# A change to a kernel

A Trainium2 kernel in raw Bass. Each change is traced through the code before it is run; then its result is given, and at the end why.

## The inputs

From the reference program:

~~~python
D_MODEL = 1024
BATCH = 1
SEQ = 256
DEPTH = 2
DEC_BATCH = 8
DEC_SEQ = 1
PAST_LEN = 2048
PAGE_SIZE = 128
N_EVEN = (DEPTH + 1) // 2
N_ODD = DEPTH // 2
MIX_A = D_MODEL // 2
MIX_B = D_MODEL - MIX_A
HG_HEAD_DIM = 128
HG_HEADS = MIX_A // HG_HEAD_DIM
GDN_HEAD_DIM = 128
GDN_HEADS = MIX_B // GDN_HEAD_DIM
GDN_CONV = 4
POOL_WINDOWS = (2, 4, 8, 16)
POOL_GROUPS = len(POOL_WINDOWS)
POOL_GROUP_DIM = D_MODEL // POOL_GROUPS
POOL_BUF = max(POOL_WINDOWS) - 1
D_FF = ((8 * D_MODEL // 3 + 127) // 128) * 128
IN_EVEN = 4 * MIX_A + 4 * MIX_B + 2 * GDN_HEADS
HG_CHUNK = 32
GDN_CHUNK = 64
EPS = 1e-6
kernel_name = 'hybrid_hgrn2_gdn_pool_decoder_step'
~~~

The reference program's inputs, by name, type and shape:

~~~text
x_prompt: float32 [1, 256, 1024]
x_sample: float32 [8, 1, 1024]
state_hgrn: float32 [1, 8, 4, 128, 128]
state_gdn: float32 [1, 8, 4, 128, 128]
state_gdn_conv: float32 [1, 8, 3, 1536]
state_pool: float32 [1, 8, 15, 1024]
hgrn_lb: float32 [1, 512]
w_in_even: float32 [1, 1024, 4104]
hgrn_norm_w: float32 [1, 128]
gdn_conv_w: float32 [1, 4, 1536]
gdn_a_log: float32 [1, 4]
gdn_dt_bias: float32 [1, 4]
gdn_norm_w: float32 [1, 128]
w_out_even: float32 [1, 1024, 1024]
pool_w_in: float32 [1, 1024, 1024]
pool_w_group: float32 [1, 4, 256, 256]
pool_scale: float32 [1, 1024]
norm_ffn1: float32 [2, 1024]
ffn1_w_gate: float32 [2, 1024, 2816]
ffn1_w_up: float32 [2, 1024, 2816]
ffn1_w_down: float32 [2, 2816, 1024]
norm_mix: float32 [2, 1024]
norm_ffn2: float32 [2, 1024]
ffn2_w_gate: float32 [2, 1024, 2816]
ffn2_w_up: float32 [2, 1024, 2816]
ffn2_w_down: float32 [2, 2816, 1024]
final_norm: float32 [1024]
~~~

## The kernel

This version passes the check below. Parts that the changes do not touch are left out, as marked.

~~~python
from contextlib import ExitStack
import numpy as np
import concourse.bass as bass
from concourse import mybir
F32 = mybir.dt.float32
F32R = mybir.dt.float32r
BF16 = mybir.dt.bfloat16
U16 = mybir.dt.uint16
ALU = mybir.AluOpType
ACT = mybir.ActivationFunctionType
P = 128
EPS = 1e-6
PROMPT, NSAMP = 256, 8
TOK = PROMPT + NSAMP
CH = PROMPT // P
D, DFF = 1024, 2816
KD, KF = D // P, DFF // P
BLK = 256
# ... lines 19 to 21 left out
CONV = 4
CT = 3 * MIX // P
# ... lines 24 to 33 left out
READ = {2: 4, 4: 6, 5: 7}
# ... lines 35 to 48 left out
C_NORM, C_SCALE, C_CONV, C_HGN, C_GDN, NPAR = 0, 56, 64, 112, 113, 114
def build(nc, A, O_):
# ... lines 51 to 57 left out
    with ctx:
# ... lines 59 to 67 left out
        hn = sb("hn", [P, KD, TOK])
        rstd = sb("rstd", [P, TOK])
        ident = sb("ident", [P, P])
        mean_w = sb("mean_w", [P, P])
# ... lines 72 to 75 left out
        par = sb("par", [P, NPAR])
        eps = sb("eps", [P, 1])
# ... lines 78 to 93 left out
        XH = sb("XH", [P, KD * TOK])
        XL = sb("XL", [P, KD * TOK])
        HS1, HS2, KP, TP = XL[:, 0:512], XL[:, 512:1024], XL[:, 1024:1536], XL[:, 1536:2048]
        PT = sb("PT", [P, 32, TOK])
# ... lines 98 to 104 left out
        rinv = sb("rinv", [P, 2])
        rsam = sb("rsam", [P, NSAMP])
# ... lines 107 to 128 left out
        PTf = PT[:, :, :].rearrange("p a b -> p (a b)")
        QP, KS = PTf[:, 16 * TOK:16 * TOK + 1024], PTf[:, 16 * TOK + 1024:16 * TOK + 2048]
        ATT = PTf[:, 16 * TOK + 2048:16 * TOK + 3072].rearrange("p (i n) -> p i n", n=P)
        hnf = hn[:, :, :].rearrange("p a b -> p (a b)")
        QG, TOTS = hnf[:, 0:1024], hnf[:, 1024:2048]
        HVT = PTf[:, 0:1024].rearrange("p (i n) -> p i n", n=P)
        HKT = PTf[:, 1024:2048].rearrange("p (i n) -> p i n", n=P)
        GG = sb("GG", [P, 4, TOK])
        SBUFS = sb("SBUFS", [P, 2, NSAMP, P])
        def SV(j):
# ... lines 139 to 141 left out
            if j in (4, 5):
                return XH[:, (j - 4) * 1024:(j - 3) * 1024].rearrange("p (b n) -> p b n", n=P)
# ... lines 144 to 153 left out
        VM = sb("VM", [96, NSAMP, P], F32R)
        WV = sb("WV", [P, 5, 32])
        CB = sb("CB", [P, CT, 24])
        SMALL = sb("SMALL", [P, 384])
        cnt = sb("cnt", [P, 4, 16])
        GB = XVK[0:8, :, :].rearrange("p i n -> p (i n)")[:, 0:8 * TOK].rearrange("p (a t) -> p a t", a=8)
        PBUFT = SBUFS[:, :, :, :].rearrange("p a b n -> p (a b n)")[:, 0:KD * NSAMP * PBUF]
        ps = ctx.enter_context(nc.psum_tensor("ps", [P, 8, 512], F32))
# ... lines 162 to 167 left out
        (hi_done, lo_done, used, silu_done, prod_done, ahi_done, alo_done, res_done,
         x_done, sq_done, ss_done, root_done, rstd_done, xwhi_done, xwlo_done,
         gate_done, sg_done, p_ready, const_done,
         pooled, dve_chain, act_chain, pool_chain) = [sem(n) for n in (
             "hi_done", "lo_done", "used", "silu_done", "prod_done", "ahi_done",
             "alo_done", "res_done", "x_done", "sq_done", "ss_done", "root_done", "rstd_done",
             "xwhi_done", "xwlo_done", "gate_done", "sg_done", "p_ready", "const_done", "pooled", "dve_chain",
             "act_chain", "pool_chain")]
        stage_sem = {}
        def st(name):
            if name not in stage_sem:
                stage_sem[name] = sem(name)
            return stage_sem[name]
        PROW = VN[:, 0:2, :].rearrange("p i n -> p (i n)")[:, 0:KD * 23]
        block = ctx.enter_context(nc.Block())
        rstd2 = rstd[:, :].unsqueeze(1).broadcast_to([P, 2, TOK])
        def group_w(half):
            return (DEC, AT)[half][:, :, :].rearrange("p a b -> p (a b)").rearrange("p (a n) -> p a n", n=256)
        def tile_of(n, z):
            return ORDER5[z] if n == 5 else z
        def parts(n):
            return (x_hi, x_lo) if n == 1 else (xw_hi, xw_lo)
        def banks_of(n, b):
            g = 4 * (b % 2) + (2 if n == 3 else 0)
# ... lines 192 to 197 stand in the diff
            return base if i is None else base + i * per
        def samples_stored(eng, bufs=range(6)):
            for r in bufs:
                eng.wait_ge(st(f"samp_out{r}"), 32 if r < 2 else 16)
        def mixer_space_free(eng):
# ... lines 203 to 207 left out
        def span(c):
            return slice(2 * P - 1, P - 1, -1) if c else slice(0, P)
        def tiles(a, l, side):
            return a.rearrange("p h (j two r) -> p h j two r", two=2, r=1 << l)[:, :, :, side, :]
        turned = [(slice(0, P), slice(0, P)), (slice(P, PROMPT), span(1)), (slice(PROMPT, TOK), slice(PROMPT, TOK))]
        def conv_acc(c):
            return (DEC, AT, VN)[c // 4][:, :, :].rearrange("p a b -> p (a b)")[:, c % 4 * PROMPT:(c % 4 + 1) * PROMPT]
# ... lines 215 to 222 left out
        def level_views(keys, l):
            half = 1 << l
            n = 512 // half
# ... lines 226 to 231 left out
            else:
                t = total(l - 1)
                out = both(KS[:, 0:512], 512 + half, l) if keys else both(QG[:, half:half + 512], 512 - half, l)
                by = bass.AP(t.tensor, t.offset + y, [list(t.ap[0]), [n + s, 2], [2, n // 2], [0, half]])
# ... lines 236 to 241 left out
        def _(sp):
            def load(s, src, i=None):
                if s >= RAW:
                    sp.wait_ge(lo_done, v(s - RAW + 1, i, 8))
                sp.dma_start(raw[:, s % RAW, :], src).then_inc(raw_in[s % RAW], 16)
            def half_block(w, b, half):
                return w[(2 * b + half) * P:(2 * b + half + 1) * P, :]
            def ffn(n):
                s0 = S_FFN[n]
                wg, wu, wd = FFN_W[n]
                if n == 0:
                    for q, w in enumerate((wg, wu)):
                        sp.dma_start(raw[:, q, 0:512], half_block(w, 0, 0)[:, 0:512]).then_inc(st(f"raw_half{q}"), 16)
                    inputs(2)
                    for q, w in enumerate((wg, wu)):
                        sp.dma_start(raw[:, q, 512:SLOT], half_block(w, 0, 0)[:, 512:SLOT]).then_inc(raw_in[q], 16)
# ... lines 258 to 265 left out
                with sp.Fori(0, NB // 2) as i:
# ... lines 267 to 272 left out
                with sp.Fori(0, (KF - 6) // 8) as i:
                    for q in range(8):
                        load(s1 + 6 + q, wd[bass.ds(i * (8 * P) + (6 + q) * P, P), :], i)
            def inputs(z):
                sp.dma_start(x[:, z:z + 2, :], x_t[z * (P // 2):(z + 2) * (P // 2), 0:2 * TOK].rearrange("p (k t) -> p k t", k=2))\
# ... lines 278 to 280 left out
            for n, b in enumerate(PROJ):
                for half in range(2):
                    load(S_PROJ + 2 * n + half, half_block(w_in[0], b, half))
            for q, (n, half) in enumerate(WO):
                load(S_WOUT + q, half_block(w_out[0], n, half))
            ffn(1)
            ffn(2)
            for q in range(8):
# ... lines 289 to 298 stand in the diff
            A = nc.scalar
            def slots(lo, hi):
                for q in range(lo, hi):
                    tick(S_PROJ + q)
            def tap0(c0):
                act.wait_ge(p_ready, c0 // 2 + 2 if c0 == 8 else (2 if c0 == 4 else 4))
                for c in range(c0, c0 + 4):
                    w = C_CONV + (CONV - 1) * CT + c
                    ins = A.activation(conv_acc(c), PT[:, 16 + c, 0:PROMPT], ACT.Identity, scale=par[:, w:w + 1])
# ... lines 308 to 316 left out
            link(A.activation(GB[:, 3, :], GB[:, 1, :], ACT.Exp, scale=-1.0))
            slots(7, 8)
            A.activation(ab8[:, 2:3], ab8[:, 1:2], ACT.Exp)
            A.activation(GB[:, 4, :], GB[:, 3, :], ACT.Ln, bias=1.0).then_inc(st("gate_act"), 1)
# ... lines 321 to 325 left out
            for g in range(2):
                for c in range(CH):
                    A.activation(C[:, 4 * g:4 * g + 4, c * P:(c + 1) * P], conv_sums(g, c), ACT.Silu)
            A.activation(C[:, 0:8, PROMPT:TOK], C[:, 0:8, PROMPT:TOK], ACT.Silu).then_inc(st("conv_silu"), 1)
# ... lines 330 to 333 left out
            A.activation(hn[:, :, :], C[:, 0:8, :], ACT.Square).then_inc(st("norm_sq"), 1)
# ... lines 335 to 344 left out
            A.activation(SMALL[:, 48:56], SMALL[:, 40:48], ACT.Exp, scale=-1.0).then_inc(st("ebt"), 1)
# ... lines 346 to 348 left out
            A.activation(RN[:, 0:HALF], ps[:, 7, 0:HALF], ACT.Sqrt, bias=eps[:, 0:1]).then_inc(st("norm_root"), 1)
            slots(18, 22)
            act.wait_ge(st("conv"), 2)
            for c in range(CH):
                A.activation(C[:, 8:12, c * P:(c + 1) * P], conv_sums(2, c), ACT.Silu)
            A.activation(C[:, 8:12, PROMPT:TOK], C[:, 8:12, PROMPT:TOK], ACT.Silu).then_inc(st("conv_silu"), 1)
            def decay_state(j):
                act.wait_ge(st(f"samp_in{j if j < 6 else j - 6}"), 16 if j < 6 else 32)
                h = j % 4
                for b in range(NSAMP):
                    col = SMALL[:, 96 + 8 * h + b:97 + 8 * h + b] if j < 4 else GG[:, h, PROMPT + b:PROMPT + b + 1]
                    ins = A.activation(SV(j)[:, b, :], SV(j)[:, b, :], ACT.Identity, scale=col)
# ... lines 361 to 369 left out
            qpv, ksv = [a.rearrange("p (c h t) -> p c h t", c=CH, h=4) for a in (QP, KS)]
            for to, tok in turned:
# ... lines 372 to 410 left out
            for l in range(1, LEVELS):
# ... lines 412 to 433 left out
                if l == 1:
                    act.wait_ge(st("kv3"), 1)
                    A.copy(KVH[:, 0, :], SMALL[:, 192:224])
                    A.copy(KVH[:, 1, :].rearrange("p (h b) -> p h b", h=4), PT[:, 8:12, PROMPT:TOK])\
                        .then_inc(st("kv_hi"), 1)
                if l == LEVELS - 1:
# ... lines 440 to 444 left out
                    A.activation(PT[:, 12:16, :], PT[:, 12:16, :], ACT.Identity, scale=par[:, C_HGN:C_HGN + 1])
                    A.activation(PT[:, 28:32, :], PT[:, 28:32, :], ACT.Identity, scale=par[:, C_GDN:C_GDN + 1])\
# ... lines 447 to 457 left out
            A.activation(RN2[0:1, 0:1], eps[0:1, 0:1], ACT.Sqrt)
            act.wait_ge(st("ho_mm"), 1)
            act.wait_ge(st("norm_ss"), 1)
            A.activation(hn[:, 0:4, 0:PROMPT], psC.rearrange("p (h c) t -> p h (c t)", h=4), ACT.Square)
            act.wait_ge(st("so"), 2)
            A.activation(hn[:, 0:4, PROMPT:TOK], O[:, 0:4, PROMPT:TOK], ACT.Square).then_inc(st("norm_sq"), 1)
            act.wait_ge(st("norm_ss"), 2)
            act.wait_ge(st("qk_n"), 2)
            A.activation(RN[:, 0:HALF], ps[:, 2, 0:HALF], ACT.Sqrt, bias=eps[:, 0:1], scale=1.0 / DH).then_inc(st("norm_root"), 1)
# ... lines 467 to 473 left out
            for c in range(CH):
                A.activation(hn[:, 4:8, c * P:(c + 1) * P], psA[:, 4 * c:4 * c + 4, :], ACT.Square)
            A.activation(hn[:, 4:8, PROMPT:TOK], O[:, 4:8, PROMPT:TOK], ACT.Square).then_inc(st("norm_sq"), 1)
            round_o(range(2, 4))
            act.wait_ge(st("norm_ss"), 3)
            A.activation(RN2[:, 0:HALF], ps[:, 6, 0:HALF], ACT.Sqrt, bias=eps[:, 0:1], scale=1.0 / DH).then_inc(st("norm_root"), 1)
# ... lines 480 to 492 left out
            for q in range(4, 8):
                tick(S_PIN + q)
            norm(5, range(4))
            tick(S_FFN[3])
            norm(5, range(4, KD))
# ... lines 498 to 503 stand in the diff
                act.wait_ge(act_chain, chain[0])
            def tick(s, i=None):
                w = s + LEAD
                if w >= TOTAL:
                    return
# ... lines 509 to 512 left out
            def square(n, z, d):
                if n:
                    act.wait_ge(x_done, 8 * (n - 1) + z + 1)
                nc.scalar.activation(hn[:, d, :], x[:, d, :], ACT.Square).then_inc(sq_done, 1)
            def scaled(n, d):
                out = parts(n)[0][:, d, :] if n < 6 else XH[:, d * TOK:(d + 1) * TOK]
                nc.scalar.activation(out, x[:, d, :], ACT.Identity,
                                     scale=par[:, 8 * n + d:8 * n + d + 1]).then_inc(xwhi_done, 1)
            def norm(n, tiles=range(KD)):
                if tiles[0] == 0:
# ... lines 523 to 529 stand in the diff
                        act.wait_ge(x_done, 8 * (n - 1) + z + 1)
                        scaled(n, d)
                        square(n, z, d)
            def root(n):
                act.wait_ge(ss_done, n + 1)
                nc.scalar.activation(rstd[:, :], ps[:, sum_bank(n), 0:TOK], ACT.Sqrt, bias=eps[:, 0:1]).then_inc(root_done, 1)
            def ffn(n):
# ... lines 537 to 546 left out
                def blk(b, i=None):
# ... lines 548 to 552 left out
                    elif n in (1, 2):
# ... lines 554 to 597 left out
            act.dma_start(par[:, :], params[:, 0:NPAR]).then_inc(st("par_in"), 16)
            act.wait_ge(const_done, 2)
            nc.scalar.activation(seed[:, :], eps[:, 0:1], ACT.Sqrt)
# ... lines 601 to 604 left out
            def quarter(s, y):
                nc.scalar.copy(w_hi[:, s, y * BLK:(y + 1) * BLK], raw[:, s, y * BLK:(y + 1) * BLK])\
# ... lines 607 to 633 left out
            scaled(0, 7)
            square(0, 3, 3)
            ffn(0)
            even_scalar(act, tick, link, norm, root)
            mixer_space_free(act)
            ffn(1)
# ... lines 640 to 655 stand in the diff
            left = [0]
            def evacuate(n):
                while left[0] <= n:
                    evac(left[0])
                    left[0] += 1
            def slots(lo, hi):
# ... lines 662 to 665 left out
            def tap(c0, j):
                back = CONV - 1 - j
                for c in range(c0, c0 + 4):
                    w = C_CONV + j * CT + c
                    acc = conv_acc(c)[:, back:PROMPT]
                    ins = V.scalar_tensor_tensor(acc, PT[:, 16 + c, 0:PROMPT - back], par[:, w:w + 1], acc, ALU.mult,
                                                 ALU.add)
                return ins
            def evac(n):
                dve.wait_ge(used, S_PROJ + 2 * n + 2)
                b, z = PROJ[n], proj_bank(n)
                for to, tok in turned if b in (4, 5) else [(slice(0, TOK), slice(0, TOK))]:
                    ins = V.tensor_tensor(PT[:, 2 * b:2 * b + 2, to], ps[:, z:z + 2, tok], rstd2[:, :, tok], ALU.mult)
# ... lines 679 to 683 left out
            V.tensor_tensor(WAB[:, :, 0:8], WAB[:, :, 0:8], par[:, 8:16].unsqueeze(2).broadcast_to([P, KD, 8]), ALU.mult)\
# ... lines 685 to 694 left out
            for to, tok in turned:
                ins = V.tensor_copy(GB[:, 7, to], ps[0:8, 7, tok])
            link(ins)
            V.tensor_scalar(GB[:, 0, :], GB[:, 7, :], ab8[:, 0:1], None, ALU.add).then_inc(st("gate_rows"), 1)
# ... lines 699 to 706 left out
            link(V.tensor_tensor(GB[:, 2, :], GB[:, 2, :], GB[:, 4, :], ALU.add))
# ... lines 708 to 719 left out
            def wall(j):
                return par[:, C_CONV + j * CT:C_CONV + (j + 1) * CT].unsqueeze(2).broadcast_to([P, CT, NSAMP])
            cs = C[:, :, PROMPT:TOK]
            hist = CB[:, :, :].rearrange("p c (b r) -> p c b r", r=CONV - 1)
            tmp = SMALL[:, 256:256 + CT * NSAMP].rearrange("p (c b) -> p c b", c=CT)
            link(V.tensor_tensor(cs, PT[:, 16:28, PROMPT:TOK], wall(CONV - 1), ALU.mult))
            for j in range(CONV - 1):
                link(V.tensor_tensor(tmp, hist[:, :, :, j], wall(j), ALU.mult))
                ins = V.tensor_tensor(cs, cs, tmp, ALU.add)
# ... lines 729 to 790 left out
            V.tensor_tensor(AT[:, 0:4, :], AT[:, 0:4, :], AT[:, 4:8, :], ALU.add).then_inc(st("gdn_in"), 1)
# ... lines 792 to 866 left out
            V.tensor_tensor(*[a.rearrange("p (c h t) -> p c h t", c=CH, h=4) for a in (QG, QP)],
                            GG[:, :, 0:PROMPT].rearrange("p h (c t) -> p c h t", c=CH), ALU.mult).then_inc(st("hg_q"), 1)
# ... lines 869 to 896 left out
            def new_state(j):
# ... lines 898 to 902 left out
                V.tensor_tensor(SV(j), SV(j), psD, ALU.add).then_inc(st("samp_new"), 1)
# ... lines 904 to 955 left out
            V.tensor_tensor(O[:, 4:8, smp], hb(rdq), hb(WV[:, 2, :]), ALU.add).then_inc(st("so"), 1)
            V.tensor_tensor(O[:, 0:4, smp], hb(SMALL[:, 256:288]), hb(WV[:, 4, :]), ALU.add).then_inc(st("so"), 1)
# ... lines 958 to 974 left out
            V.tensor_tensor(HS2, HS2, ps[:, 3, :], ALU.add).then_inc(st("hs2"), 1)
# ... lines 976 to 982 left out
            def factors(y):
                f = (RN, RN2)[y][:, 0:HALF]
                dve.wait_ge(st("norm_root"), y + 2)
                V.reciprocal(f, f).then_inc(st("norm_r"), 1)
# ... lines 987 to 1005 left out
            V.tensor_tensor(S2[:, :, :], S2[:, :, :], psB[:, 4:8, :], ALU.add).then_inc(st("s2"), 1)
# ... lines 1007 to 1034 left out
        def odd_vector(dve, tick, link, residual, root_inverse):
            V = nc.vector
            W = PAD + TOK
            up = PTf[:, 0:KD * W].rearrange("p (k t) -> p k t", k=KD)
            wa = PTf[:, KD * W:2 * KD * W].rearrange("p (k t) -> p k t", k=KD)
            wb = PTf[:, 2 * KD * W:3 * KD * W].rearrange("p (k t) -> p k t", k=KD)
            dve.wait_ge(x_done, 8 * 4)
# ... lines 1042 to 1045 left out
            end = PAD + PROMPT
            for m, gi in enumerate(GROUPS):
                pair, w = slice(2 * gi, 2 * gi + 2), WINDOWS[gi]
# ... lines 1049 to 1054 left out
                u, us = up[:, pair, PAD:PAD + PROMPT], up[:, pair, PAD + PROMPT:]
                out = hn[:, pair, :]
# ... lines 1057 to 1059 left out
                if gi == 0:
                    V.memset(out[:, :, 0:1], 0.0)
                    V.tensor_tensor(out[:, :, 1:PROMPT], u[:, :, 0:PROMPT - 1], u[:, :, 1:PROMPT], ALU.subtract)
                    V.scalar_tensor_tensor(out[:, :, PROMPT:TOK], us, -1.0, hs, ALU.mult, ALU.add)\
                        .then_inc(st("pool_d"), 1)
                    continue
                src, dst = up, wa
                for step in range(gi + 1):
                    back = 1 << step
                    lo = 2 * back - 1
                    link(V.tensor_tensor(dst[:, pair, lo:end], src[:, pair, lo:end], src[:, pair, lo - back:end - back],
                                         ALU.add))
                    src, dst = dst, (wb if dst is wa else wa)
                win = src[:, pair, PAD:PAD + PROMPT]
                first = V.tensor_tensor(win[:, :, 0:16], win[:, :, 0:16], cnt[:, gi, :].unsqueeze(1).broadcast_to([P, 2, 16]), ALU.mult)
                V.scalar_tensor_tensor(out[:, :, PROMPT:TOK], us, 1.0 / w - 1.0, hs, ALU.mult, ALU.add)
                link(first)
                V.scalar_tensor_tensor(out[:, :, 0:PROMPT], win, 1.0 / w, u, ALU.mult, ALU.subtract).then_inc(st("pool_d"), 1)
                if m < 2:
                    tick(S_PIN + 2 * m + 3)
            for some in (range(4), range(4, 8)):
                residual(par[:, C_SCALE:C_SCALE + 8], lambda d: (st("group_done"), GROUPS.index(d // 2) + 1), 5, some)
# ... lines 1082 to 1084 left out
        def _(dve):
            chain = [0]
            def link(ins):
                chain[0] += 1
                ins.then_inc(dve_chain, 1)
                dve.wait_ge(dve_chain, chain[0])
# ... lines 1091 to 1093 left out
                    return
                dve.wait_ge(hi_done, v(w + 1, i, 8))
                nc.vector.tensor_tensor(w_lo[:, w % SPL, :], raw[:, w % RAW, :],
                                        w_hi[:, w % SPL, :].bitcast(F32), ALU.subtract).then_inc(lo_done, 1)
            def residual(scale, ended, n=None, tiles=range(KD)):
                for z in tiles:
# ... lines 1100 to 1105 stand in the diff
                        weighted(n, z - 1)
                if n is not None and n < 6:
                    weighted(n, tiles[-1])
            def weighted(n, z):
                dve.wait_ge(xwhi_done, 8 * n + z + 1)
                d = tile_of(n, z)
                hi, lo = parts(n)
                nc.vector.scalar_tensor_tensor(lo[:, d, :], x[:, d, :], par[:, 8 * n + d:8 * n + d + 1],
                                               hi[:, d, :].bitcast(F32), ALU.mult, ALU.subtract)\
                    .then_inc(xwlo_done, 1)
            def root_inverse(n):
                dve.wait_ge(root_done, n + 1)
                nc.vector.reciprocal(rstd[:, :], rstd[:, :]).then_inc(rstd_done, 1)
                dve.wait_ge(rstd_done, n + 1)
# ... lines 1120 to 1190 left out
            def constants():
                dve.wait_ge(st("consts"), 1)
                link(nc.vector.tensor_tensor(fold[:, :], ident[:, 0:32], ident[:, 32:64], ALU.add))
                link(nc.vector.tensor_tensor(fold[:, :], fold[:, :], ident[:, 64:96], ALU.add))
                link(nc.vector.tensor_tensor(fold[:, :], fold[:, :], ident[:, 96:128], ALU.add))
                f3 = fold[0:96, :].rearrange("p (h b) -> p h b", h=4)
                nc.vector.tensor_tensor(headm[:, :], f3[:, :, 0], f3[:, :, 1], ALU.add)
                link(nc.vector.tensor_tensor(diagm[:, :], f3[:, 0, :], f3[:, 1, :], ALU.add))
                for b in range(2, NSAMP):
                    if b < 4:
                        nc.vector.tensor_tensor(diagm[:, :], diagm[:, :], f3[:, b, :], ALU.add)
                    ins = nc.vector.tensor_tensor(headm[:, :], headm[:, :], f3[:, :, b], ALU.add)
                    if b < NSAMP - 1:
                        link(ins)
                nc.vector.tensor_scalar(par[:, C_SCALE:C_SCALE + 2], par[:, C_SCALE:C_SCALE + 2], 1.0 / WINDOWS[0], None, ALU.mult)
# ... lines 1206 to 1210 left out
            nc.vector.memset(mean_w[:, :], 1.0 / D).then_inc(const_done, 1)
            nc.vector.memset(eps[:, :], EPS)
# ... lines 1213 to 1216 left out
            def quarter(s, y):
                dve.wait_ge(*((hi_done, s + 1) if y == 3 else (st("hi_part"), QUARTERS.index((s, y)) + 1)))
                nc.vector.tensor_tensor(w_lo[:, s, y * BLK:(y + 1) * BLK], raw[:, s, y * BLK:(y + 1) * BLK],
                                        w_hi[:, s, y * BLK:(y + 1) * BLK].bitcast(F32), ALU.subtract)\
# ... lines 1221 to 1242 left out
                quarter(3, y)
            ffn(0)
            even_vector(dve, tick, link, residual, weighted, root_inverse)
            mixer_space_free(dve)
            ffn(1)
# ... lines 1248 to 1267 stand in the diff
            for q in range(2):
                blk_slot(S_PROJ + 2 + q, q, 0)
            def slots(lo, hi):
                for q in range(lo, hi):
                    n = q // 2
                    if q == 30:
                        pe.wait_ge(st("inv_tc"), 1)
                    elif n >= 2 and q % 2 == 0:
# ... lines 1276 to 1303 left out
            for c in range(CH):
                ins = mm(ps[:, 6, 32 + 4 * c:36 + 4 * c], causal[:, c, :], gt[:, c, 0, 0:4], start=True, stop=True)
            ins.then_inc(st("cum_mm"), 1)
            for i, (c, h) in enumerate(ch):
                ins = mm(psA[:, i, :], gt[:, c, 0, h:h + 1].broadcast_to([P, P]), causal[:, c, :], start=True, stop=True)
# ... lines 1309 to 1312 left out
            for y in range(2):
                for i in range(2):
                    for h in range(4):
                        ins = mm(ps[32 * h:32 * h + 32, 7, 0:HALF], rows_of(2 * y + i),
                                 hn[:, 4 * y + h, i * HALF:(i + 1) * HALF], start=y + i == 0, stop=y + i == 2)
# ... lines 1318 to 1323 left out
            for y, t0 in ((0, 4), (1, 0)):
                if y:
                    pe.wait_ge(st("qk_n"), 1)
                for h in range(4):
                    rows = slice(32 * h, 32 * h + 32)
                    for i in range(2):
                        one = 32 * h + 4 * t0 + 8 * i
                        ins = mm(ps[:, 4 + h, i * HALF:(i + 1) * HALF], ident[rows, one:one + 1].broadcast_to([32, P]),
# ... lines 1332 to 1564 left out
        def odd_tensor(pe, mm, three, first_slots, xw_slot):
# ... lines 1566 to 1569 left out
            for q in range(2, 8):
                banks = (2 * (q // 2) + 2) % 8
                if banks == sum_bank(4) and q % 2 == 0:
                    pe.wait_ge(root_done, 5)
                elif q % 2 == 0:
                    pe.wait_ge(x_done, 8 * 3 + banks + 2)
# ... lines 1576 to 1585 left out
        def _(pe):
# ... lines 1587 to 1594 left out
            def blk_slot(s, half, banks, i=None, k_wait=None, hi=x_hi, lo=x_lo, order=range(KD)):
# ... lines 1596 to 1608 left out
            def norm(n):
                alone = range(POOLED[n], KD)
                for z in alone:
                    pe.wait_ge(sq_done, 8 * n + z + 1)
                    mm(ps[:, sum_bank(n), 0:TOK], mean_w[:, :], hn[:, tile_of(n, z), :], start=z == alone[0], stop=False)
                pe.wait_ge(pooled, n + 1)
                mm(ps[:, sum_bank(n), 0:TOK], mean_w[:, :], hn[:, tile_of(n, 0), :], start=not alone, stop=True)\
                    .then_inc(ss_done, 1)
            def first_slots(s, banks, n):
                pe.wait_ge(x_done, 8 * (n - 1) + banks + 2)
# ... lines 1619 to 1621 left out
            def opening():
                def quarters(s, bank, ks):
                    for k in ks:
# ... lines 1625 to 1628 left out
                        pe.wait_ge(xwhi_done, k + 1)
# ... lines 1630 to 1647 left out
                pe.wait_ge(root_done, 1)
# ... lines 1649 to 1651 left out
            def ffn(n):
                s0, b0, nn = S_FFN[n], NB * n, FFN_NORM[n]
                def blk(b, i=None):
                    s = s0 + 4 * (b - b0)
                    banks, up_banks = banks_of(n, b - b0)
                    if n == 3 and b == b0:
                        pe.wait_ge(prod_done, b)
                        pe.wait_ge(x_done, 8 * 4 + 2)
                        xw_slot(s, 0, banks, 5)
                        pe.wait_ge(x_done, 8 * 4 + 4)
# ... lines 1662 to 1673 left out
                    if b == b0:
                        pe.wait_ge(x_done, 8 * nn)
# ... lines 1676 to 1693 left out
                free, last = ((6, 7, 0, 1), range(2, 6)) if n == 3 else (range(4, 8), range(4))
# ... lines 1695 to 1697 left out
                down(0, last).then_inc(used, 1)
                down(1, last).then_inc(used, 1)
# ... lines 1700 to 1710 left out
            for _ in range(WARM):
                mm(ps[:, 0, 0:P], mean_w[:, :], mean_w[:, :], start=True, stop=True)
            ffn(0)
            even_tensor(pe, mm, three, blk_slot, first_slots, xw_slot)
            ffn(1)
            ffn(2)
            odd_tensor(pe, mm, three, first_slots, xw_slot)
# ... lines 1718 to 1747 stand in the diff
            n_chain = [0]
            def link(ins):
                n_chain[0] += 1
                ins.then_inc(pool_chain, 1)
                pool.wait_ge(pool_chain, n_chain[0])
            link(G.memset(ident[:, :], 0.0))
            G.affine_select(out=ident[:, :], in_=ident[:, :], compare_op=ALU.not_equal, fill=1.0, base=0,
                            pattern=[[-1, P]], channel_multiplier=1).then_inc(st("consts"), 1)
            link(G.memset(ab8[:, :], 0.0))
            pool.dma_start(ab8[0:4, 0:1], dt_bias.rearrange("a h -> h a")).then_inc(st("ab_in"), 16)
            pool.dma_start(ab8[0:4, 1:2], a_log.rearrange("a h -> h a")).then_inc(st("ab_in"), 16)
            link(G.memset(WAB[:, :, :], 0.0))
            pool.dma_start(WAB[:, :, 0:8], w_ab[:, :].rearrange("p (k n) -> p k n", n=8))\
                .then_inc(st("ab_in"), 16)
            def sum_squares(n):
                acc = hn[:, tile_of(n, 0), :]
                pool.wait_ge(sq_done, 8 * n + 1)
                for z in range(1, POOLED[n]):
                    pool.wait_ge(sq_done, 8 * n + z + 1)
                    ins = G.tensor_tensor(acc, acc, hn[:, tile_of(n, z), :], ALU.add)
                    if z < POOLED[n] - 1:
                        link(ins)
                ins.then_inc(pooled, 1)
            sum_squares(0)
            G.memset(causal[:, :, :], 1.0)
            link(G.memset(strict[:, :, :], 1.0))
            for c, d in ((0, 1), (1, -1)):
                G.affine_select(out=causal[:, c, :], in_=causal[:, c, :], compare_op=ALU.is_ge, fill=0.0, base=0,
                                pattern=[[d, P]], channel_multiplier=-d)
                G.affine_select(out=strict[:, c, :], in_=strict[:, c, :], compare_op=ALU.is_gt, fill=0.0, base=0,
                                pattern=[[d, P]], channel_multiplier=-d)
            G.memset(lvl[:, 0:2 * LEVELS, :], 0.0)
            link(G.tensor_copy(lvl[:, 2 * LEVELS, :], ident[:, :]))
            for l in range(LEVELS):
# ... lines 1782 to 1784 left out
                for m, side, lo, hi in ((l, 1, 0, h - 1), (LEVELS + l, 0, h, 2 * h - 1)):
                    part = lvl[:, m, :].rearrange("p (j two r) -> p j two r", two=2, r=h)[:, :, side, :]
                    link(G.memset(part, 1.0))
                    link(G.affine_select(out=part, in_=part, compare_op=ALU.is_ge, fill=0.0, base=-lo,
                                         pattern=pat, channel_multiplier=1))
                    link(G.affine_select(out=part, in_=part, compare_op=ALU.is_ge, fill=0.0, base=hi,
                                         pattern=neg, channel_multiplier=-1))
            link(G.memset(qscale[:, :], 1.0))
            for h in range(4):
                ins = G.memset(qscale[32 * h:32 * h + 16, :], DH ** -0.5)
# ... lines 1795 to 1815 left out
            link(G.memset(part_sel[:, :], 0.0))
            G.memset(part_sel[:, 24:32], 1.0).then_inc(st("consts"), 1)
            pool.wait_ge(st("consts"), 3)
            pool.wait_ge(x_done, 8)
            pool.wait_ge(used, S_PROJ + 3)
            load_state(2)
            G.memset(KTf[:, 128:256], 0.0).then_inc(st("qk_zero"), 1)
            G.memset(KTf[:, 768:896], 0.0).then_inc(st("qk_zero"), 1)
            pool.wait_ge(p_ready, 6)
            G.tensor_copy(CROW.rearrange("p (c r) -> p c r", c=CT), PT[:, 16:16 + CT, PROMPT - 3:TOK]).then_inc(st("crow"), 1)
# ... lines 1826 to 1828 left out
            for l in range(LEVELS):
                out = total(l)
                if l == 0:
                    gv = GG[:, :, 0:PROMPT].rearrange("p h (c j two) -> p c h j two", c=CH, two=2)
                    out, sides = out.rearrange("p (c h j) -> p c h j", c=CH, h=4), (gv[:, :, :, :, 0], gv[:, :, :, :, 1])
# ... lines 1834 to 1836 left out
                ins = G.tensor_tensor(out, *sides, ALU.mult)
# ... lines 1838 to 1843 left out
            for j in range(9):
                if 1 <= j < 8:
# ... lines 1846 to 1848 left out
                    G.tensor_tensor(*level_queries(j - 1), ALU.mult).then_inc(st("hg_lvl"), 1)
# ... lines 1850 to 1864 left out
            for half in range(2):
                pool.wait_ge(used, S_FFN[2] + 10 + 12 * half)
                pool.dma_start(group_w(half), pool_grp[0, 2 * half:2 * half + 2]
# ... lines 1868 to 1870 left out
            pool.dma_start(PBUFT, pool_hist[:, 0:KD * NSAMP * PBUF]).then_inc(st("pbuf_in"), 16)
            pool.wait_ge(st("pbuf_in"), 16)
            hist = PBUFT.rearrange("p (k b r) -> p k b r", k=KD, b=NSAMP)
            sums = SMALL[:, 64:128].rearrange("p (k b) -> p k b", k=KD)
            for gi, w in enumerate(WINDOWS):
                pair = slice(2 * gi, 2 * gi + 2)
                rows = [hist[:, pair, :, PBUF - 1 - t] for t in range(w - 1)]
                ins = G.tensor_copy(sums[:, pair, :], rows[0])
                for row in rows[1:]:
                    link(ins)
                    ins = G.tensor_tensor(sums[:, pair, :], sums[:, pair, :], row, ALU.add)
                if gi:
                    link(ins)
                    ins = G.tensor_scalar(sums[:, pair, :], sums[:, pair, :], 1.0 / w, None, ALU.mult)
            ins.then_inc(st("hist_sums"), 1)
            sum_squares(4)
            pool.wait_ge(st("pool_d"), 4)
            up = PTf[:, 0:KD * (PAD + TOK)].rearrange("p (k t) -> p k t", k=KD)
            G.tensor_copy(PROW.rearrange("p (k r) -> p k r", k=KD), up[:, :, PAD + PROMPT - PBUF:PAD + TOK]).then_inc(st("prow"), 1)
            pool.wait_ge(st("prow"), 1)
# ... lines 1891 to 1896 stand in the diff
        "ffn2_w_up", "ffn2_w_down"]
_BLOCKED = ["w_in_even", "w_out_even", "pool_w_in", "ffn1_w_gate", "ffn1_w_up", "ffn2_w_gate", "ffn2_w_up"]
_OUTS = [(1, PROMPT, D), (P, KD * NSAMP), (1, 1, HEADS, DH, DH), (1, 1, HEADS, DH, DH), (P, CT * (CONV - 1 + NSAMP)),
         (P, KD * (PBUF + NSAMP)), (1, NSAMP, HEADS, DH, DH), (1, NSAMP, HEADS, DH, DH), (1, NSAMP, CONV - 2, 3 * MIX),
         (1, NSAMP, PBUF - 1, D)]
def slots(w):
    return w.reshape(len(w), 2, 4, P, -1, BLK).transpose(0, 4, 1, 3, 2, 5).reshape(len(w), -1, SLOT)
def padded(a):
    return np.pad(a, ((0, 0), (0, -a.shape[1] % 64)))
def layout(inputs):
    out = {name: inputs[name] for name in _INS}
    w = inputs["w_in_even"]
    out["w_in_even"] = w[:, :, :16 * BLK]
# ... lines 1910 to 1917 left out
    out["conv_hist"] = padded(inputs["state_gdn_conv"][0].reshape(NSAMP * (CONV - 1), CT, P).transpose(2, 1, 0).reshape(P, -1))
    out["pool_hist"] = padded(inputs["state_pool"][0].reshape(NSAMP, PBUF, KD, P).transpose(3, 2, 0, 1).reshape(P, -1))
    out["w_gates"] = w[0, :, 16 * BLK:].reshape(KD, P, 8).transpose(1, 0, 2).reshape(P, KD * 8)
    return out
def gather(outs):
    outs[1] = rows_of(outs[1], KD)[:, None]
    conv, pooled = rows_of(outs[4], CT), rows_of(outs[5], KD)
    outs[4], outs[5] = conv[None, None, :CONV - 1], pooled[None, None, :PBUF]
    outs[8] = np.concatenate([outs[8], conv[None, CONV - 1:, None]], axis=2)
    outs[9] = np.concatenate([outs[9], pooled[None, PBUF:, None]], axis=2)
# ... lines 1928 to 1930 left out
def kernel(**inputs):
# ... lines 1932 to 1934 left out
    arrays, ins, outs = {}, [], []
# ... lines 1936 to 1939 left out
    for i, shape in enumerate(_OUTS):
        outs.append(nc.dram_tensor(f"out_{i}", shape, F32, kind="ExternalOutput").ap())
# ... lines 1942 to 1944 left out
~~~

## The check

Each version is built for the chip and then run in the instruction-level simulator with its race detector on. The run must end, and the outputs must be finite and agree with the reference within bounds. A version can fail by a data race, a semaphore race, a deadlock, NaN or inf, wrong values, a read of memory that it has not written, or a refusal by the build. The simulator fills memory that was never written with NaN and refuses most reads of bytes that still belong to an earlier tile.

## Change 1, to the kernel above

~~~diff
--- before.py
+++ after.py
@@ -192,6 +192,8 @@
             return g, (g + 2) % 8
         def proj_bank(n):
             return 4 if n == 15 else 2 * ((n + 1) % 2)
+        def out_bank(c, d):
+            return (2 + d // 2, (6, 7, 2, 3)[d // 2])[c]
         def sum_bank(n):
             return SUMB[n]
         def v(base, i, per):
@@ -289,10 +291,11 @@
                 load(S_PIN + q, half_block(pool_in[0], 3 - q // 2, q % 2))
             ffn(3)
             for c, half in ((0, 0), (0, 1), (1, 0)):
-                sp.wait_ge(st(f"y_ok{half}"), c + 1)
+                sp.wait_ge(st("y_ok0"), 2 * c + half + 1)
+                sp.wait_ge(st("y_ok1"), 2 * c + half + 1)
                 sp.dma_start(y_prompt[0, c * P:(c + 1) * P, half * 512:(half + 1) * 512],
                              PTf[:, c * D + half * 512:c * D + half * 512 + 512]).then_inc(st("y_out"), 16)
-            sp.wait_ge(st("y_ok1"), 3)
+            sp.wait_ge(st("y_sam"), 1)
             sp.dma_start(y_sample[:, :], PTf[:, 2 * D:2 * D + KD * NSAMP]).then_inc(st("y_out"), 16)
             sp.wait_ge(st("y_out"), 16 * 5)
         def even_scalar(act, tick, link, norm, root):
@@ -498,6 +501,8 @@
         @block.scalar
         def _(act):
             chain = [0]
+            LAST = ((slice(0, P), (st("x_last"), 1), st("sq_last"), st("scaled_last")),
+                    (slice(P, TOK), (x_done, 8 * 6), sq_done, xwhi_done))
             def link(ins):
                 chain[0] += 1
                 ins.then_inc(act_chain, 1)
@@ -523,7 +528,13 @@
                     nc.scalar.activation(seed[:, :], eps[:, 0:1], ACT.Sqrt)
                 for z in tiles:
                     d = tile_of(n, z)
-                    if n == 6:
+                    if (n, z) == (6, KD - 1):
+                        for part, ready, squared, out in LAST:
+                            act.wait_ge(*ready)
+                            nc.scalar.activation(hn[:, d, part], x[:, d, part], ACT.Square).then_inc(squared, 1)
+                            nc.scalar.activation(XH[:, d * TOK:(d + 1) * TOK][:, part], x[:, d, part], ACT.Identity,
+                                                 scale=par[:, 8 * n + d:8 * n + d + 1]).then_inc(out, 1)
+                    elif n == 6:
                         square(n, z, d)
                         scaled(n, d)
                     else:
@@ -640,16 +651,23 @@
             ffn(2)
             odd_scalar(act, tick, norm, root)
             ffn(3)
-            act.wait_ge(ss_done, 7)
-            nc.scalar.activation(rinv[:, 0:2], ps[:, 0:2, 0], ACT.Sqrt, bias=eps[:, 0:1]).then_inc(root_done, 1)
-            act.wait_ge(rstd_done, 7)
-            for c in range(CH):
-                act.wait_ge(st("y_T"), 2 * c + 1)
-                nc.scalar.activation(PTf[:, c * D:c * D + 512], ps[:, 2 + 2 * c, :], ACT.Identity,
+            def root_of(n, out, sums):
+                act.wait_ge(ss_done, n)
+                nc.scalar.activation(out, sums, ACT.Sqrt, bias=eps[:, 0:1]).then_inc(root_done, 1)
+            def finish(c, half):
+                act.wait_ge(rstd_done, 7 + c)
+                act.wait_ge(st("y_T"), 4 * c + 2 * half + 1)
+                to = c * D + 512 * half
+                nc.scalar.activation(PTf[:, to:to + BLK], ps[:, out_bank(c, 4 * half), 0:BLK], ACT.Identity,
                                      scale=rinv[:, c:c + 1]).then_inc(st("y_ok0"), 1)
-            act.wait_ge(ss_done, 8)
-            nc.scalar.activation(rsam[:, :], ps[:, 6, 0:NSAMP], ACT.Sqrt, bias=eps[:, 0:1]).then_inc(root_done, 1)
-            act.wait_ge(st("y_ok1"), 2)
+            root_of(7, rinv[:, 0:1], ps[:, 0, 0:1])
+            finish(0, 0)
+            finish(0, 1)
+            root_of(8, rinv[:, 1:2], ps[:, 1, 0:1])
+            root_of(9, rsam[:, :], ps[:, 0, 0:NSAMP])
+            finish(1, 0)
+            finish(1, 1)
+            act.wait_ge(st("y_ok1"), 4)
             act.dma_start(y_prompt[0, P:2 * P, 512:D], PTf[:, D + 512:2 * D]).then_inc(st("y_out"), 16)
         def even_vector(dve, tick, link, residual, weighted, root_inverse):
             V = nc.vector
@@ -1100,6 +1118,11 @@
                     d = tile_of(n, z)
                     dve.wait_ge(*ended(d))
                     sc = scale if isinstance(scale, float) else scale[:, d:d + 1]
+                    if (n, z) == (6, KD - 1):
+                        for part, done in ((slice(0, P), st("x_last")), (slice(P, TOK), x_done)):
+                            nc.vector.scalar_tensor_tensor(x[:, d, part], ps[:, d, 0:TOK][:, part], sc, x[:, d, part],
+                                                           ALU.mult, ALU.add).then_inc(done, 1)
+                        continue
                     nc.vector.scalar_tensor_tensor(x[:, d, :], ps[:, (z + 2) % 8 if n == 5 else d, 0:TOK], sc, x[:, d, :], ALU.mult, ALU.add)\
                         .then_inc(x_done, 1)
                     if n is not None and n < 6 and z > tiles[0]:
@@ -1248,20 +1271,26 @@
             ffn(2)
             odd_vector(dve, tick, link, residual, root_inverse)
             ffn(3)
-            dve.wait_ge(root_done, 7)
-            nc.vector.reciprocal(rinv[:, :], rinv[:, :]).then_inc(rstd_done, 1)
-            dve.wait_ge(rstd_done, 7)
-            for c in range(CH):
-                dve.wait_ge(st("y_T"), 2 * c + 2)
-                nc.vector.tensor_scalar(PTf[:, c * D + 512:(c + 1) * D], ps[:, 3 + 2 * c, :], rinv[:, c:c + 1],
+            def inverse_of(n, a):
+                dve.wait_ge(root_done, n)
+                nc.vector.reciprocal(a, a).then_inc(rstd_done, 1)
+                dve.wait_ge(rstd_done, n)
+            def finish(c, half):
+                dve.wait_ge(st("y_T"), 4 * c + 2 * half + 2)
+                to = c * D + 512 * half + BLK
+                nc.vector.tensor_scalar(PTf[:, to:to + BLK], ps[:, out_bank(c, 4 * half + 2), 0:BLK], rinv[:, c:c + 1],
                                         None, ALU.mult).then_inc(st("y_ok1"), 1)
-            dve.wait_ge(root_done, 8)
-            nc.vector.reciprocal(rsam[:, :], rsam[:, :]).then_inc(rstd_done, 1)
-            dve.wait_ge(rstd_done, 8)
+            inverse_of(7, rinv[:, 0:1])
+            finish(0, 0)
+            finish(0, 1)
+            inverse_of(8, rinv[:, 1:2])
+            finish(1, 0)
+            inverse_of(9, rsam[:, :])
             dve.wait_ge(xwhi_done, 8 * 7)
             nc.vector.tensor_tensor(PTf[:, 2 * D:2 * D + KD * NSAMP].rearrange("p (k b) -> p k b", k=KD),
                                     XH[:, :].rearrange("p (k t) -> p k t", k=KD)[:, :, PROMPT:TOK],
-                                    rsam[:, :].unsqueeze(1).broadcast_to([P, KD, NSAMP]), ALU.mult).then_inc(st("y_ok1"), 1)
+                                    rsam[:, :].unsqueeze(1).broadcast_to([P, KD, NSAMP]), ALU.mult).then_inc(st("y_sam"), 1)
+            finish(1, 1)
         def even_tensor(pe, mm, three, blk_slot, first_slots, xw_slot):
             tr = nc.tensor.transpose
             first_slots(S_PROJ, 2, 1)
@@ -1718,30 +1747,38 @@
             ffn(3)
             def back(c, tiles):
                 for d in tiles:
-                    ins = nc.tensor.transpose(ps[:, 2 + 2 * c + d // 4, d % 4 * P:(d % 4 + 1) * P],
+                    ins = nc.tensor.transpose(ps[:, out_bank(c, d), d % 2 * P:(d % 2 + 1) * P],
                                               XH[:, d * TOK + c * P:d * TOK + (c + 1) * P], ident[:, :])
-                return ins
-            def token_sums(z):
-                for c in range(CH):
-                    ins = mm(ps[:, c, 0:1], hn[:, z, c * P:(c + 1) * P], mean_w[:, 0:1], start=z == 6, stop=z == 7)
-                return ins
+                    if d % 2:
+                        ins.then_inc(st("y_T"), 1)
+            def token_sums(c, z, first, last):
+                return mm(ps[:, c, 0:1], hn[:, z, c * P:(c + 1) * P], mean_w[:, 0:1], start=first, stop=last)
             pe.wait_ge(xwhi_done, 8 * 6 + 4)
             pe.wait_ge(x_done, 8 * 5 + 7)
             back(0, range(2))
             pe.wait_ge(sq_done, 8 * 6 + 7)
-            token_sums(6)
-            back(0, range(2, 4)).then_inc(st("y_T"), 1)
+            token_sums(0, 6, True, False)
+            back(0, range(2, 4))
+            pe.wait_ge(st("sq_last"), 1)
+            token_sums(0, 7, False, False)
             pe.wait_ge(pooled, 7)
-            token_sums(0)
+            token_sums(0, 0, False, True).then_inc(ss_done, 1)
+            pe.wait_ge(xwhi_done, 8 * 6 + 7)
+            pe.wait_ge(st("scaled_last"), 1)
+            back(0, range(4, 8))
+            token_sums(1, 6, True, False)
+            token_sums(1, 0, False, False)
             pe.wait_ge(sq_done, 8 * 7)
-            token_sums(7).then_inc(ss_done, 1)
+            token_sums(1, 7, False, True).then_inc(ss_done, 1)
+            pe.wait_ge(x_done, 8 * 6)
             pe.wait_ge(xwhi_done, 8 * 7)
-            back(0, range(4, 8)).then_inc(st("y_T"), 1)
-            back(1, range(4)).then_inc(st("y_T"), 1)
-            back(1, range(4, 8)).then_inc(st("y_T"), 1)
-            for z in (6, 0, 7):
-                ins = mm(ps[:, 6, 0:NSAMP], mean_w[:, :], hn[:, z, PROMPT:TOK], start=z == 6, stop=z == 7)
-            ins.then_inc(ss_done, 1)
+            back(1, range(4))
+            pe.wait_ge(st("sam_sum"), 1)
+            pe.wait_ge(root_done, 7)
+            mm(ps[:, 0, 0:NSAMP], mean_w[:, :], hn[:, 0, PROMPT:TOK], start=True, stop=True).then_inc(ss_done, 1)
+            pe.wait_ge(st("y_ok0"), 1)
+            pe.wait_ge(st("y_ok1"), 1)
+            back(1, range(4, 8))
         @block.gpsimd
         def _(pool):
             G = nc.gpsimd
@@ -1891,6 +1928,13 @@
             store(pool_p[:, :], PROW)
             sum_squares(5)
             sum_squares(6)
+            pool.wait_ge(pooled, 7)
+            for z in (6, 7):
+                pool.wait_ge(sq_done, 8 * 6 + z + 1)
+                ins = G.tensor_tensor(hn[:, 0, PROMPT:TOK], hn[:, 0, PROMPT:TOK], hn[:, z, PROMPT:TOK], ALU.add)
+                if z == 6:
+                    link(ins)
+            ins.then_inc(st("sam_sum"), 1)
             pool.wait_ge(st("stored"), outs[0])
 _INS = ["state_hgrn", "state_gdn", "state_gdn_conv", "state_pool", "w_in_even", "gdn_a_log", "gdn_dt_bias",
         "w_out_even", "pool_w_in", "pool_w_group", "ffn1_w_gate", "ffn1_w_up", "ffn1_w_down", "ffn2_w_gate",
~~~

### Trace

1. The hunks.
 - `out_bank(c, d)` is new: c=0 gives banks 2,2,3,3,4,4,5,5; c=1 gives 6,6,7,7,2,2,3,3.
 - SP waits on `y_ok0` and `y_ok1` at 2c+half+1, then on `y_sam` 1.
 - ACT gets `LAST`: for n=6, z=7 the square and scale are split at column 128, with `x_last`, `sq_last`, `scaled_last`.
 - ACT's tail has `root_of` 7, 8, 9 and four `finish` calls. DVE's tail has `inverse_of` 7, 8, 9, four `finish` calls and the sample product.
 - DVE's `residual` splits the last tile.
 - PE's tail is rewritten: `token_sums` per chunk, `back` per tile pair, and a sample sum into bank 0.
 - Pool adds tiles 6 and 7 into `hn[:, 0, PROMPT:TOK]` and raises `sam_sum`.

2. Counts for the split last tile. `LAST` raises `sq_done` and `xwhi_done` once for z=7, from the second part, so both end at 56 as before. `x_done` also gets one increment, from the second part, ending at 48. Does anyone need the whole tile through `x_done`? ACT waits `x_last` 1 for columns 0:128 and `x_done` 48 for 128:264. DVE's queue is strict FIFO and the increments are attached to the instructions. The pair writes disjoint columns, so neither depends on the other.

3. PSUM on the last residual. `ffn(3)` leaves its output for d in bank d. DVE reads bank 7 twice for z=7. For n=6, is `tile_of(6, 7)` = 7? Yes, since `tile_of` only reorders n=5. Which banks may PE write during this? `back(0, range(2))` writes bank 2 after `x_done` 47, when tiles 0..6 are drained. Banks 0 to 6 are free; only bank 7 is still read. Chunk 0 uses 2,3,4,5 and the sums use 0 and 1. Bank 7 first takes `back(1, range(4))`, behind `pe.wait_ge(x_done, 8 * 6)`. That closes the residual's bank 7.

4. PE order by hand.
 - After `xwhi_done` 52 and `x_done` 47: transposes of d=0,1 into bank 2, columns 0:256, `y_T` 1. XH tiles 0..3 are covered by 52.
 - `sq_done` 55: `token_sums(0, 6, True, False)` opens bank 0. Then d=2,3 into bank 3, `y_T` 2.
 - `sq_last` 1: tile 7 added for columns 0:128. `pooled` 7: tile 0 added, `stop=True`, `ss_done` 7.
 - `xwhi_done` 55 and `scaled_last` 1: d=4..7 into banks 4 and 5, `y_T` 3 and 4.
 - `token_sums(1, 6, True, False)`, tile 0, then `sq_done` 56 and tile 7, `ss_done` 8.
 - `x_done` 48, `xwhi_done` 56: d=0..3 of chunk 1 into banks 6 and 7, `y_T` 5 and 6.
 - `sam_sum` 1, `root_done` 7: sample sum into bank 0, `ss_done` 9.
 - `y_ok0` 1, `y_ok1` 1: d=4..7 into banks 2 and 3, `y_T` 7 and 8.

5. Is `y_T` consumed at matching counts? ACT waits 4c+2·half+1: 1, 3, 5, 7. DVE waits 2, 4, 6, 8. ACT reads `out_bank(c, 4*half)`: 2, 4, 6, 2. DVE reads `out_bank(c, 4*half+2)`: 3, 5, 7, 3. These match tiles 0-1, 4-5 (ACT) and 2-3, 6-7 (DVE). Destinations: ACT 0:256 and 512:768, DVE 256:512 and 768:1024 of each chunk. The four quarters tile 0:1024.

6. Are the reused banks drained? Bank 2 was read by ACT `finish(0, 0)`, `y_ok0` 1; bank 3 by DVE `finish(0, 0)`, `y_ok1` 1. Both are waited for before `back(1, range(4, 8))`. Each of these semaphores comes from one engine only, so the count is unambiguous.

7. Bank 0 for the sample sum. ACT's `root_of(7, ...)` reads `ps[:, 0, 0:1]` and raises `root_done` 7; PE waits for it before overwriting. No other reader of chunk 0's sum in bank 0 exists. Bank 1 is read by `root_of(8)` after `ss_done` 8, and PE never writes it afterwards. PE's write to bank 0 comes after `sam_sum` too. ACT's `root_of(9)` waits `ss_done` 9.

8. Does the sample sum cover all tiles? `sum_squares(6)` adds tiles 1 up to `POOLED[6]-1` into tile 0. The old `token_sums(6)`, `token_sums(0)`, `token_sums(7)` shows tiles 6, 0, 7 stand alone, so `POOLED[6]` is 6. Pool then adds 6 and 7 to the columns 256:264, so the single matmul covers everything with `mean_w`.

9. Who reads `hn[:, 0, PROMPT:TOK]` while Pool changes it? `token_sums(0, 0)` reads columns 0:128 and `token_sums(1, 0)` reads 128:256. Neither touches 256:264. PE reads these only after `sam_sum`. Pool's own order: `pool.wait_ge(pooled, 7)` closes the previous add, `link(ins)` closes z=6 before z=7. Pool waits `sq_done` 55 and 56. `sq_done` 56 comes from ACT's second part, which writes columns 128:264 of tile 7; Pool reads only 256:264. Good.

10. PE's `token_sums(1, 0, False, False)` has no fresh wait, but `pooled` 7 was waited for earlier on PE. `token_sums(1, 6)` reads tile 6, covered by `sq_done` 55. The `sq_done` 55 wait cannot be met early, as the first part of tile 7 raises only `sq_last`.

11. Does `has_written` survive? Group in bank 0: start at tile 6, then tiles 7 and 0 without start. Transposes go to banks 2 to 7, so their clearing touches neither sums bank. Bank 1's group runs without interruption. Two transposes per bank clear bits but not data, and nothing accumulates there. fp32 transposes keep input dtype: XH and `ident` are F32 as before.

12. ACT on deadlock. ACT: root 7; `finish(0,0)` waits `rstd_done` 7, `y_T` 1; `finish(0,1)` `y_T` 3; root 8 waits `ss_done` 8; root 9 waits `ss_done` 9; `finish(1,0)` waits `rstd_done` 8, `y_T` 5. PE's `ss_done` 9 needs `root_done` 7 and `sam_sum`, neither needing ACT's later work. Before ACT's tail its `norm(6)` gives `sq_done` 56 once DVE's `x_done` 48 arrives. DVE: inverse 7, finishes at `y_T` 2 and 4, inverse 8 needs `root_done` 8, `finish(1,0)` `y_T` 6, inverse 9 needs `root_done` 9, sample product, `finish(1,1)` `y_T` 8. PE's last `back` needs `y_ok0` 1 and `y_ok1` 1, both early. No cycle.

13. Do the DVE finishes have their scale? `rinv[:, 0:1]` is closed by `rstd_done` 7, `rinv[:, 1:2]` by 8, on DVE itself. ACT's c=1 waits `rstd_done` 8. Does ACT's root 8 writing column 1 of `rinv` clash with reads of column 0? Different bytes. A semaphore question: `root_done` 8 and 9 are both raised by ACT in order; PE waits 7 and DVE 7, 8, 9. `rstd_done` is raised by DVE only. `ss_done` by PE only.

14. `ss_done` thresholds before: n=0..5 gives 6, norm 6 is the tail's, so 7 is right. `root_done` likewise goes from 6 to 7, as the old `dve.wait_ge(root_done, 7)` shows.

15. SP's stores. For (0,0) both at 1: columns 0:512 complete. (0,1) both at 2: 512:1024. (1,0) both at 3. `y_ok1` 4 on ACT for the last: DVE's half; does the ACT half 512:768 have a wait? `finish(1, 1)` on ACT writes `PTf[:, D+512:D+768]`, then `act.wait_ge(st("y_ok1"), 4)` precedes `act.dma_start(y_prompt[0, P:2 * P, 512:D], PTf[:, D + 512:2 * D])`. That covers DVE's quarter only. ACT's own `finish(1, 1)` raises `y_ok0` to 4, and nobody waits for 4. Previously the ACT-issued DMA read columns written wholly by DVE, covered by `y_ok1` 2. Now 256 of its 512 columns come from the ACT datapath.

16. Can another wait imply it? DVE's `finish(1, 1)` waits `y_T` 8, raised by PE, with no dependence on ACT's `finish(1, 1)`. PE's last waits are `y_ok0` 1. So `y_ok1` 4 says nothing of `y_ok0` 4. Is issue order enough? The DMA is dispatched by ACT's sequencer and runs on the SDMA engines; the Trainium skill's PSUM page says the sequencer only waits for prior instructions to be dispatched, not completed. The DMA may therefore read `PTf[:, D+512:D+768]` while the activation is writing. The file's own style agrees: `store` on Pool follows `pool.wait_ge(st("prow"), 1)` after Pool's own copy.

17. Remaining places. `y_sam` 1 covers the sample product, which waits `xwhi_done` 56 and `rstd_done` 9. Total `y_out` is 5 stores, 80: three plus the sample from SP, one from ACT. `XH` for the first part of tile 7 is covered by `scaled_last`. New semaphores number four (`x_last`, `sq_last`, `scaled_last`, `y_sam`) plus `sam_sum`; the total cannot be formed from the printed lines.

18. Weighing. The banks, counts, accumulation groups and queue cycles close. One fault stands: the last prompt store reads ACT's quarter with no wait for `y_ok0` 4, an unordered SBUF write and DMA read on every schedule, whatever the timing. The race detector is expected to report it as a data race.

Verdict before the run: it fails with a data race (chance of passing: 10 in 100).

### Result

The version failed with a data race.

~~~text
RaceCondition: Single-core race (core 0)
READ(PT) without proper synchronization with prior op WRITE(PT) which is Activation instruction #706, but this READ is only synchronized with Activation instructions through #704. The current op is SDMA packets on HWDGE queue of Activation (qActDynamicHW) engines 0,1,2,3,4,5,6,7,8,9,10,11,12,13,14,15 (#1 on engine 0).
Prior Instruction I-2333 : ACT Activation wait:S[y_T]>=7 out=[dt.float32@PT_set+1536:[[8448, 128], [1, 256]]] in=[dt.float32@ps_set+1024:[[4096, 128], [1, 256]], 0, dt.float32@rinv_set+1:[[2, 128], [1, 1]], 0] func=ActivationFunctionType.Identity  update:S[y_ok0]++1
Current Instruction I-2335 : ACT DMACopy wait:S[y_ok1]>=4 out=[dt.float32@out_0_set+131584:[[1024, 128], [1, 512]]] in=[dt.float32@PT_set+1536:[[8448, 128], [1, 512]]] queue=qActDynamicHW mode=Copy oob_is_err=True cce_op=AluOpType.bypass single_packet=False ant_dge_precooked=True  update:S[y_out]+=16
~~~

## Trying a fix

Steps 15 and 16 found this fault. The write of `PT_set+1536`, 256 columns, is ACT's `finish(1, 1)`, instruction #706, and raises `y_ok0`; the store reads 512 columns from the same offset after only `y_ok1` 4. The store needs `y_ok0` 4 as well.

~~~diff
--- before.py
+++ after.py
@@ -668,4 +668,5 @@
             finish(1, 0)
             finish(1, 1)
+            act.wait_ge(st("y_ok0"), 4)
             act.wait_ge(st("y_ok1"), 4)
             act.dma_start(y_prompt[0, P:2 * P, 512:D], PTf[:, D + 512:2 * D]).then_inc(st("y_out"), 16)
~~~

`y_ok0` is raised only by ACT's four `finish` calls, so 4 means that the last quarter has landed, and `y_ok1` 4 covers DVE's. The increments precede the wait in ACT's queue, so it adds no cycle. SP's three stores already wait for both semaphores, and the sample store for `y_sam`. What remains is a second fault hidden behind this one, in the left-out lines or in the split last tile. Chance of passing: 85 in 100.

The patched version passed the check.

The run confirms that the added wait cures the race; the patched version was not run on a chip. It adds no more order than needed, because the last store reads both quarters, and it keeps every part of the change. The other three prompt stores already wait for both semaphores, so the printed lines show no other place to mend. The pass vouches for the hunks only together, as no run tested one alone.

## Why change 1 failed

Before the change the 512 columns of this store came wholly from DVE, so `y_ok1` 2 protected them and ACT's issue order did not matter.

The rule that decides the case is in the Trainium skill's PSUM page: a sequencer waits for earlier instructions to be dispatched, not completed. On a chip the same ordering is missing, so stale columns could be stored. How often the timing would expose this was not run.

The trace in hindsight. The forecast was right. Steps 15 and 16 decided it and hold: the first asks who writes each half of the 512 columns, and the second rules out `y_ok1` 4 and issue order as cover for ACT's half.

Recounted: `y_T` thresholds 1, 3, 5, 7 and 2, 4, 6, 8; final `sq_done` and `xwhi_done` 56; `x_done` 48; five `y_out` stores, 80. Step 8 infers `POOLED[6]` = 6, whose definition is left out, and step 17 leaves the semaphore total open. The patched version builds and passes, so for this check the semaphores suffice and the sample sum agrees with the reference; it also shows no race in the bank reuse of steps 6 and 7 and no deadlock, as step 12 expected.

To carry over. When a region that one engine used to write is divided between two engines, check that each DMA that reads both parts is ordered after both writes. It can wait on both completion semaphores, or on one that implies the other. Issue order on the engine that issues the DMA does not replace a wait for that engine's own write.
